# A change to a kernel

A Trainium2 kernel in raw Bass. Each change is traced through the code before it is run; then its result is given, and at the end why.

## The inputs

From the reference program:

~~~python
D_MODEL = 2048
BATCH = 1
SEQ = 512
DEPTH = 2
DEC_BATCH = 8
DEC_SEQ = 1
PAST_LEN = 512
PAGE_SIZE = 128
N_A = DEPTH // 2
N_B = DEPTH - N_A
D_POOL = D_MODEL
POOL_WINDOWS = (2, 4, 8, 16)
N_POOL_GROUPS = len(POOL_WINDOWS)
POOL_GROUP = D_POOL // N_POOL_GROUPS
POOL_BUF = max(POOL_WINDOWS) - 1
HEAD_DIM = 128
N_HEADS = D_MODEL // HEAD_DIM
N_KV = 4
GROUP_REP = N_HEADS // N_KV
D_ATT = N_HEADS * HEAD_DIM
D_KV = N_KV * HEAD_DIM
N_BRANCH = 3
CMP_LEN = 32
CMP_STRIDE = 16
SLC_BLOCK = 64
N_SEL = 8
WINDOW = 512
N_BUCKETS = 32
MAX_DISTANCE = 128
Q_BLOCK = 32
RMS_EPS = 1e-6
SCALE = HEAD_DIM ** -0.5
NEG_INF = -1e30
FORCE_SCORE = 1e9
kernel_name = 'yoco_pool_nsa_decode_step'
~~~

The reference program's inputs, by name, type and shape:

~~~text
x_prompt: float32 [1, 512, 2048]
x_sample: float32 [8, 1, 2048]
state_pool: float32 [1, 8, 15, 2048]
cache_k_cmp: float32 [40, 128, 4, 128]
cache_v_cmp: float32 [40, 128, 4, 128]
cache_k_slc: float32 [40, 128, 4, 128]
cache_v_slc: float32 [40, 128, 4, 128]
state_k_win: float32 [8, 512, 4, 128]
state_v_win: float32 [8, 512, 4, 128]
page_table: int32 [8, 4]
c_prompt: float32 [1, 2048]
c_sample: float32 [8, 2048]
g_norm: float32 [2, 2048]
w_ada: float32 [2, 2048, 6144]
b_ada: float32 [2, 6144]
w_in_a: float32 [1, 2048, 4096]
w_grp: float32 [1, 4, 512, 512]
pool_scale: float32 [1, 2048]
w_out_a: float32 [1, 2048, 2048]
g_kv: float32 [2048]
w_kv: float32 [2048, 3072]
pe_k: float32 [32, 128]
w_ck1: float32 [4096, 128]
w_ck2: float32 [128, 128]
pe_v: float32 [32, 128]
w_cv1: float32 [4096, 128]
w_cv2: float32 [128, 128]
rel_bias: float32 [32, 16]
w_in_b: float32 [1, 2048, 8240]
w_out_b: float32 [1, 2048, 2048]
g_final: float32 [2048]
~~~

## The kernel

This version passes the check below. Parts that the changes do not touch are left out, as marked.

~~~python
from contextlib import ExitStack
import numpy as np
import concourse.bass as bass
from concourse import mybir
F32 = mybir.dt.float32
F32R = mybir.dt.float32r
I32 = mybir.dt.int32
ALU = mybir.AluOpType
ACT = mybir.ActivationFunctionType
AX = mybir.AxisListType
P = 128
DM = 2048
KT = DM // P
TP, TS = 512, 8
T = TP + TS
HT = T // 2
# ... lines 17 to 86 left out
            self.base, self.n = self.start + i * self.per, 0
            body(i)
            assert self.n == self.per
    def ended(self, turns):
        self.base, self.n = self.start + turns * self.per, 0
def looped(eng, own, turns, body, head=1, tail=0):
    for i in range(head):
        own.turn(i, body)
    if turns > head + tail:
        with eng.Fori(head, turns - tail) as i:
            own.turn(i, body)
    for i in range(turns - tail, turns):
        own.turn(i, body)
    own.ended(turns)
Q_U, Q_Z, Q_MIX, Q_OA, Q_KV, Q_G, Q_P, Q_H, Q_OB = 0, 8, 16, 18, 26, 38, 39, 67, 83
D_U, D_Z, D_MIX, D_OA, D_KV, D_G, D_H, D_OB = 0, 8, 16, 24, 32, 44, 45, 61
Q_END = 91
P_0 = 4 * Q_P
N_PAIR, N_PROD = 16, 7
assert P_0 + N_PAIR * N_PROD == 4 * Q_H
# ... lines 107 to 113 stand in the diff
def ada_tile_at(n):
    s, r = divmod(n, SEC)
    if n < N_FIRST:
        return s, r // KT, r % KT, n % RING0, n // RING0 + 1
    return s, r // KT, r % KT, RING0 + (n - N_FIRST) % RING, (n - N_FIRST) // RING + 1
TILES = [0, 5, 5, 5, 5, 6, 5, 5, 6, 5, 5, 6, 6, 0, 0, 0]
def tiles_of_set(n):
    return range(sum(TILES[:n]), sum(TILES[:n + 1]))
def rows_of_set(n):
    return range(2 * n, 2 * n + 2) if n < 10 else range(0)
def bias_of_set(n):
    return {10: range(0, 3), 11: range(3, 6)}.get(n, range(0))
def squares_of_set(n):
# ... lines 127 to 137 stand in the diff
    A = ins
    (y_prompt, y_sample, pool_p, k_cmp_p, v_cmp_p, k_slc_p, v_slc_p, k_win_p, v_win_p,
     pool_s, k_cmp_s, v_cmp_s, k_slc_s, v_slc_s, k_win_s, v_win_s) = outs
    with ExitStack() as ctx:
        def sem(name):
            return ctx.enter_context(nc.semaphore(name))
        def dram(name, shape):
            return nc.dram_tensor(name, shape, F32, kind="Internal").ap()
        BASE = 16512
        cursor = [BASE]
        def place(name, shape, dt=F32):
            n = int(np.prod(shape[1:])) * 4
            t = nc.alloc_sbuf_tensor_at(name, list(shape), dt, offset=cursor[0])
            cursor[0] += (n + 31) // 32 * 32
            return t
        RAW = [place(f"raw{i}", [P, 4, 256]) for i in range(4)]
        HI = [place(f"w_hi{i}", [P, 4, 256], F32R) for i in range(2)]
        LO = [place(f"w_lo{i}", [P, 4, 256], F32R) for i in range(2)]
        CON = place("consts", [P, NCONST])
        MODT = place("modT", [P, 2 * ML, NC])
# ... lines 158 to 168 left out
        X = place("x", [P, KT, T])
# ... lines 170 to 278 left out
        P1C = place("product1_copy", [P, HT])
        P5C = place("product5_copy", [P, HT])
# ... lines 281 to 285 left out
        RB = [place(f"block{i}", [P, 8, P]) for i in range(5)]
# ... lines 287 to 298 left out
        U2 = place("u2", [P, HT])
# ... lines 300 to 364 left out
        S = [bank(f"work{i}") for i in range(3)]
# ... lines 366 to 381 left out
        hi_ready = sem("hi_ready")
        lo_ready = sem("lo_ready")
        w_used = sem("w_used")
# ... lines 385 to 391 left out
        dve_set = sem("dve_set")
# ... lines 393 to 395 left out
        s_cz = sem("pool_zeros")
# ... lines 397 to 410 left out
        h_ready = sem("h_ready")
# ... lines 412 to 439 left out
        cw1 = sem("hidden_done")
# ... lines 441 to 447 left out
        t_sums = sem("t_sums_ready")
        s_sum = sem("s_sums_ready")
# ... lines 450 to 491 left out
        def halves(ap):
            return [ap[:, 0:HT], ap[:, HT:T]]
# ... lines 494 to 505 left out
        def _(sp):
            o = Own(sp, None)
            def load(q, j, src, n=256):
                wait(sp, lo_ready, 4 * q + j - 3)
                sp.dma_start(RAW[j][:, :, 0:n], src).then_inc(raw_full[j], 16)
# ... lines 511 to 570 left out
            for j in range(4):
                sp.wait_ge(lo_ready, 4 * (Q_G - 1) + j + 1)
                w_c1(W1P, 0, s_cwp, j, 4)
            sp.wait_ge(w_used, 4 * Q_G - 1)
            w_c1(W1P, 1, s_cwp, 0, 4)
            w_c1(W1P, 1, s_cwp, 2, 4)
            sp.wait_ge(w_used, 4 * Q_G)
            w_c1(W1P, 1, s_cwp, 1, 4)
            w_c1(W1P, 1, s_cwp, 3, 4)
            for n in range(25, 30):
                sp.wait_ge(tm_ready, n + 1)
                rows = P if n < 29 else TS
                dst = kv_out_p[5][(n - 25) * P:(n - 24) * P] if n < 29 else kv_out_s[5]
                sp.dma_start(dst, TM[n % 4][0:rows, :]).then_inc(tm_last[min(n - 25, 1)], 16)
            sp.wait_ge(cw1, 17)
            for j in range(4):
                load(Q_G, j, cols(w_b, j, 4 * DM, 48), 48)
            def block_load(q, role, k0, c0):
                at = (q % 2) * DM + (q // 2) * 256 + c0
                sp.dma_start(RB[role][:, :, :], w_b.rearrange("(k p) n -> p k n", p=P)[:, k0:k0 + 8, at:at + P]).then_inc(raw_full[role], 16)
# ... lines 591 to 609 stand in the diff
                    pair_store(q - 1, 0)
            def head_tables(i, hh):
                wait(sp, a_done, 6 * i + (hh - 1))
                h = lambda w: w[bass.ds(i, 1)] if not isinstance(i, int) else w[i:i + 1]
                src = h(pair_scr[0])[:, :, TP * hh:TP * hh + TP].rearrange("o p n -> (o p) n")
                sp.dma_start(QS[:, hh, :], src).then_inc(head_in[hh], 16)
                wait(sp, negm, 6 * i + (hh - 1))
                at = 2 * i + hh
                src = (b_scr[bass.ds(at, 1)] if not isinstance(at, int) else b_scr[at:at + 1]).rearrange("o p n -> (o p) n")
                sp.dma_start(BH[:, hh, :], src).then_inc(head_in[hh], 16)
            def heads(i):
# ... lines 621 to 627 stand in the diff
                        sp.wait_ge(s_bscr, 16 * (NH // 4))
                        for c in range(2):
                            sp.wait_ge(st_out[c], 16 * (N_PAIR - 1))
                    if k == 2 and not first:
                        head_tables(i, 0)
                    if k == 3:
                        if first:
                            head_tables(i, 0)
                        head_tables(i, 1)
                    if k == 3 and first:
                        pair_store(N_PAIR - 1, 1)
                        pair_store(N_PAIR - 1, 0)
                        for c in range(2):
                            sp.wait_ge(st_out[c], 16 * N_PAIR)
            looped(sp, o, N_TURN, heads)
            page_of = [[sp.value_load(PTAB[0:1, bass.ds(b * NPG + t, 1)], min_val=0, max_val=A["cache_k_slc"].shape[0] - 1)
                        for t in range(NPG)] for b in range(TS)]
            def sample_set(n):
                i, b, kind = n % NSET, n % TS, n // TS
                if n < 5:
                    sp.wait_ge(w_used, 4 * (Q_OB - 1) + (1, 1, 2, 3, 4)[n])
                elif n < NSET:
                    sp.wait_ge(c_done, 48)
                    sp.wait_ge(dve_set, SET_HEADS)
# ... lines 652 to 682 left out
        def _(pool):
# ... lines 684 to 696 left out
            nc.gpsimd.memset(CTF[:, :, :], 0.0).then_inc(s_cz, 1)
            nc.gpsimd.memset(PEZ[:, :, :, :], 0.0).then_inc(s_cz, 1)
# ... lines 699 to 703 left out
            def apply(a):
                l = a
                for k in range(KT):
                    pool.wait_ge(tn_ready, KT * a + k + 1)
                    wait(pool, h_ready, 2 * KT * a + k - 2)
                    tn, hf = TN[k % 2][:, TP:T], (X[:, k, :] if a else HF[k % 3])[:, TP:T]
# ... lines 710 to 733 left out
            for c in range(4):
                pool.wait_ge(w_used, 4 * (Q_U + c + 1) + 2)
                pool.dma_start(x_scr[:, 4 * c * T:4 * (c + 1) * T], flat(X[:, 4 * c:4 * c + 4, :])).then_inc(s_x0, 16)
# ... lines 737 to 743 left out
            for g, w in enumerate(WINDOWS):
                for k in range(4 * g, 4 * g + 4):
# ... lines 746 to 755 left out
                    last = nc.gpsimd.tensor_tensor(u, s_[:, 16:16 + TP], u, ALU.subtract)
# ... lines 757 to 761 left out
            for c in range(4):
                pool.wait_ge(acc_free, 2 * (D_MIX + 2 * c + 2))
                pool.dma_start(flat(X[:, 4 * c:4 * c + 4, :]), x_scr[:, 4 * c * T:4 * (c + 1) * T]).then_inc(s_x1[c], 16)
# ... lines 765 to 768 left out
                               bass.AP(tensor=g_scr.tensor, offset=at, ap=[[0, TS], [2 * GLEN, REP], [1, 513]])).then_inc(s_bds, 16)
            for n in range(NH // 4):
                pool.wait_ge(w_used, 4 * Q_OA + 8 + 4 * n)
                pool.dma_start(b_scr[4 * n:4 * n + 4], bass.AP(tensor=g_scr.tensor, offset=4 * n * 2 * GLEN + P,
                                                               ap=[[2 * GLEN, 4], [-1, P], [1, 512]])).then_inc(s_bscr, 16)
            def kv_rows(i):
                for t in range(5):
                    n = 5 * i + t
                    if n < 2 * TS:
                        c, b = divmod(n, TS)
                        pool.dma_start((k_win_s, v_win_s)[c][b, 0:TP - 1], A[("state_k_win", "state_v_win")[c]][b, 1:TP]).then_inc(s_copy, 16)
                    pool.wait_ge(tm_ready, n + 1)
                    rows = P if t < NT else TS
                    dst = kv_out_p[i][t * P:(t + 1) * P] if t < NT else kv_out_s[i]
                    if i < 2 and t < NT:
                        dst = kv_out_p[i].rearrange("(n l) c -> l n c", l=CS_)[4 * t:4 * t + 4]
                    pool.dma_start(dst, TM[n % 4][0:rows, :]).then_inc(tm_out[n % 4], 16)
            pool.wait_ge(h_ready, 2 * KT)
            pool.dma_start(x_scr, flat(X[:, :, :])).then_inc(s_xs, 16)
            for i in range(5):
                kv_rows(i)
# ... lines 790 to 804 stand in the diff
                for i in range(2):
                    pool.wait_ge(s_co[kv][i], 16 * 4)
            for s in range(4):
                pool.wait_ge(tm_out[s], 16 * len([n for n in range(25) if n % 4 == s]))
            for i in range(2):
                pool.wait_ge(tm_last[i], 16 * (1, 4)[i])
            def gates_out():
                pool.wait_ge(acc_free, 2 * (D_G + 1))
                for br in range(NBR):
                    for g in range(NKV):
                        pool.dma_start(bass.AP(tensor=gd_scr.tensor, offset=br * P + g * 32, ap=[[1, REP], [4, TS]]),
                                       GF[br * NH + g * REP:br * NH + g * REP + REP, TP:T],
                                       allow_slow_non_contiguous=True).then_inc(s_gd, 16)
                pool.wait_ge(s_gd, 16 * 12)
            gates_out()
            pool.wait_ge(s_vcp, 16)
            def group_of(i):
                return i // 2
            def v_load(i):
                g = group_of(i)
# ... lines 825 to 839 left out
            pool.wait_ge(st_out[0], 16 * (N_PAIR - 1))
            pool.wait_ge(st_out[1], 16 * (N_PAIR - 1))
            z_load(0)
            pool.wait_ge(st_added, 5 * (N_PAIR - 1) + 4)
            vc_load(0)
            def heads(i):
                first, last_turn = isinstance(i, int) and i == 0, isinstance(i, int) and i == N_TURN - 1
                for u in range(6):
# ... lines 848 to 864 left out
                    if u == 2 and first:
                        for c in range(2):
                            pool.wait_ge(st_out[c], 16 * N_PAIR)
                        pool.wait_ge(st_added, 5 * N_PAIR)
                        pool.dma_start(KCS[:, :, :], kcs_scr.rearrange("b p n -> p b n")).then_inc(s_cin[0], 16)
                    if u == 3 and not last_turn:
# ... lines 871 to 876 left out
            nc.gpsimd.memset(PX[:, :], 0.0).then_inc(s_cz, 1)
# ... lines 878 to 882 left out
            for n in range(2 * TS):
# ... lines 884 to 887 left out
                if n == 2:
                    pool.wait_ge(dve_set, SET_HEADS)
# ... lines 890 to 900 left out
            pool.dma_start(flat(X[:, :, :]), x_scr).then_inc(s_xb, 16)
# ... lines 902 to 905 left out
        def _(act):
            o = Own(act, None)
            def hi(q, j, fewer=0):
                act.wait_ge(raw_full[j], 16 * (q + (1 - fewer)))
                wait(act, w_used, 4 * q + j - 1)
                n = P if isinstance(q, int) and q == Q_G else 256
                nc.scalar.activation(HI[j % 2][:, :, 0:n], RAW[j][:, :, 0:n], ACT.Copy).then_inc(hi_ready, 1)
# ... lines 913 to 916 left out
            def square(r, k, slot):
# ... lines 918 to 921 left out
                nc.scalar.activation(to[:, :], dyn(X, k).rearrange("p o t -> p (o t)"), ACT.Square).then_inc(sq_ready, 1)
# ... lines 923 to 925 left out
            def rms(r):
                act.wait_ge(stat_done, r + 1)
                bank, to = (S, RMS) if r else (D, RSTD)
                for half in range(2):
                    last = nc.scalar.activation(to[:, half * HT:(half + 1) * HT], bank[half][:, 0:HT], ACT.Sqrt,
                                                scale=1.0 / DM, bias=CON[:, C_EPS:C_EPS + 1])
                last.then_inc(rms_ready, 1)
            def hidden(n, kv, out, bank=2):
                act.wait_ge(cw1, n + 1)
                wait(act, cw2, n - 1)
                nc.scalar.activation(out[kv][:, :], (S[2] if bank == 2 else D[3])[:, 0:NKV * NCMP], ACT.Silu, bias=PEC[:, kv:kv + 1]).then_inc(csr, 1)
            def pages_out(n, slot, used=None):
                if used is None:
                    wait(act, cw1, n - 1)
# ... lines 940 to 967 left out
            def apply(a):
                l = a
                for k in range(KT + 1):
                    if k < KT:
                        act.wait_ge(tn_ready, KT * a + k + 1)
                        wait(act, h_ready, 2 * KT * a + k - 2)
                        nc.scalar.activation((X[:, k, :] if a else HF[k % 3])[:, 0:TP], TN[k % 2][:, 0:TP], ACT.Identity,
                                             scale=AMOD[:, l, k, 0:1], bias=MODT[:, ML * l + k, 0:1]).then_inc(hf_ready, 1)
                    if k and a < 2:
                        act.wait_ge(hf_ready, KT * a + k)
                        act.wait_ge(hfs_ready, KT * a + k)
                        if a == 1:
                            act.wait_ge(w_used, 4 * (Q_G - 1) + (k - 1) // 4 + 1)
                        nc.scalar.activation(HH[:, k - 1, :], X[:, k - 1, :] if a else HF[(k - 1) % 3][:, :], ACT.Copy).then_inc(hhi_ready, 1)
# ... lines 982 to 987 left out
                    if a == 1 and k == 2:
                        hi(Q_G - 1, 3)
# ... lines 990 to 996 left out
            def evac(dst, mm):
                for half, h in enumerate(halves(dst)):
                    last = nc.scalar.activation(h, D[2 * mm + half][:, 0:HT], ACT.Copy)
# ... lines 1000 to 1015 left out
            def z_pairs(i):
# ... lines 1017 to 1023 left out
                for mm in range(2):
                    dense_tile(Q_Z + i, D_Z + i, mm)
                    for half, h in enumerate(halves(dyn(ZS, 2 * i + mm).rearrange("p o t -> p (o t)"))):
                        last = nc.scalar.activation(h, D[2 * mm + half][:, 0:HT], ACT.Silu)
# ... lines 1028 to 1057 left out
            def kv_hi(k):
                act.wait_ge(w_used, 4 * (Q_OA + 7) + k // 4 + 1)
                act.wait_ge(acc_free, 2 * D_OA + k + 1)
                nc.scalar.activation(HH[:, k, :], X[:, k, :], ACT.Copy, scale=vec(2, k)).then_inc(hhi_ready, 1)
# ... lines 1062 to 1070 left out
            for k in range(8, 12):
                kv_hi(k)
            hi(Q_KV, 1)
            for k in range(12, 14):
                kv_hi(k)
            squares(1, 7)
            for k in range(14, 16):
                kv_hi(k)
            hi(Q_KV, 2)
            rms(1)
            hi(Q_KV, 3)
            hi(Q_KV + 1, 0)
            def kv_pair(i):
                for qq, j in ahead(Q_KV + i):
                    if not (i == 11 and j in (0, 3)):
                        hi(qq, j)
            for i in range(1, 12):
                kv_pair(i)
            act.wait_ge(amod, 2)
            act.wait_ge(s_xs, 16)
# ... lines 1091 to 1097 stand in the diff
                    for s in range(4):
                        act.wait_ge(tm_out[s], 16 * len([m for m in range(25) if m % 4 == s]))
                    for s in range(2):
                        act.wait_ge(tm_last[s], 16 * (1, 4)[s])
                else:
                    act.wait_ge(t_sums, (1, 3, 4, 2)[n])
                k0, at = ((0, 0), (8, HT), (8, 0), (0, HT))[n]
                nc.scalar.activation(TH[:, k0:k0 + 8, at:at + HT], X[:, k0:k0 + 8, at:at + HT], ACT.Copy).then_inc(hhi_ready, 1)
            def block_hi(p):
                q, s = divmod(p, N_PROD)
                if s in (S_P1, S_P4, S_P2):
                    act.wait_ge(raw_full[PROD_ROLE[s]], 16 * (Q_P + q + 1))
                else:
                    act.wait_ge(s_sum, 4 * q + {S_P5: 1, S_P6: 2, S_P7: 3, S_P3: 4}[s])
                act.wait_ge(w_used, P_0 + max(p - 2, 0 if p else -4))
                nc.scalar.activation(HB[slot_of(p)][:, :, :], RB[PROD_ROLE[s]][:, :, :], ACT.Copy).then_inc(hi_ready, 1)
            def shaped(q):
                return dict(func=ACT.Silu) if q % 2 else dict(func=ACT.Copy, scale=SCALE)
            def pair_out(q, c):
                act.wait_ge(st_added, 5 * q + (5, 4)[c])
                at = (HT, 0)[c]
# ... lines 1119 to 1122 left out
            hi(Q_G, 0)
            hi(Q_G, 1)
            hi(Q_G, 2)
            t_hi(0)
            hi(Q_G, 3)
# ... lines 1128 to 1130 left out
            act.wait_ge(w_used, 4 * (Q_G + 1))
            for half in range(2):
                last = nc.scalar.activation(GF[:, half * HT:(half + 1) * HT], D[2 + half][0:48, 0:HT], ACT.Sigmoid)
# ... lines 1134 to 1136 left out
            for p in range(N_PROD * N_PAIR):
                q, s = divmod(p, N_PROD)
                if s in (S_P1, S_P5):
                    act.wait_ge(w_used, P_0 + p + 1)
                    wait(act, st_added, 5 * (q - 1) + 4)
                    nc.scalar.activation((P1C, P5C)[s][:, :], D[s][:, 0:HT], ACT.Copy).then_inc(st_copied, 1)
                    if s == S_P1 and q:
                        pair_out(q - 1, 0)
                elif s == S_P2:
                    if q == N_PAIR - 1:
                        hi(Q_H, 0, FEWER)
                    act.wait_ge(w_used, P_0 + p + 1)
# ... lines 1149 to 1151 left out
                    nc.scalar.activation(STG[0][:, 0:HT], D[0][:, 0:HT], **shaped(q)).then_inc(st_copied, 1)
                    pair_out(q, 1)
                if p + 3 < N_PROD * N_PAIR:
# ... lines 1155 to 1157 left out
            pair_out(N_PAIR - 1, 0)
# ... lines 1159 to 1179 left out
                        last = nc.scalar.activation(PTH[:, at:at + w], S[b][:, 0:w], ACT.Copy)
                        last.then_inc(pt_ready, 1)
            def z_out(i, b, mm):
                dense_tile(Q_H + 2 * i + b, D_H + 2 * i + b, mm)
                wait(act, y_add, 4 * i)
                for half in range(2):
                    nc.scalar.activation(ZB[:, b + 1, mm, half * HT:(half + 1) * HT], D[2 * mm + half][:, 0:HT], ACT.Silu)
                to = dyn(SZD[:, b + 1], 2 * i + mm).rearrange("p o b -> p (o b)")
                nc.scalar.activation(to, D[2 * mm + 1][:, TP - HT:HT], ACT.Silu).then_inc(acc_free, 1)
            def heads(i):
                first, last_turn = isinstance(i, int) and i == 0, isinstance(i, int) and i == N_TURN - 1
                def quarters(ks):
                    for k in ks:
                        hi(Q_H + 2 * i + k // 4, k % 4, FEWER)
                for u in range(6):
                    if u == 1:
                        act.wait_ge(vcg_in, 16 * (i + 1))
                        nc.scalar.activation(VCGH[:, :], VCG[:, :], ACT.Copy).then_inc(vh_ready, 1)
                    if u == 3:
                        act.wait_ge(vg_in, 32 * (i + 1))
# ... lines 1200 to 1206 stand in the diff
                            z_out(i, 0, 0)
# ... lines 1208 to 1217 stand in the diff
                    turned(i, 7)
                    z_out(i, 1, 0)
                    z_out(i, 1, 1)
            looped(act, o, N_TURN, heads, 1, 1)
            nc.scalar.activation(STAT[:, 14:15], CON[:, 0:1], ACT.Exp)
            def exp_sample(n):
                act.wait_ge(sd_step, n + 1)
                src = (SC[:, :], SD[1][:, :], SD[0][:, :])[n]
                nc.scalar.activation(src, src, ACT.Exp, bias=SST[:, n:n + 1], accum_out=SST[:, 4 + n:5 + n]).then_inc(sd_exp, 1)
            def rows_out(n):
                wait(act, dsc, n - 1)
                for g in (1, 3):
                    act.wait_ge(ctr, 64 + 4 * n + g + 1)
                    nc.scalar.activation(RT_T[n % 2][:, g, :], S[(4 * n + g) % 3][:, :], ACT.Copy).then_inc(ctre[1], 1)
            for n in range(2 * TS):
                rows_out(n)
                if n == 8:
                    exp_sample(0)
                if n == 12:
                    exp_sample(1)
# ... lines 1238 to 1259 left out
        def _(dve):
            o = Own(dve, own["dve"])
            V = nc.vector
            def lo(q, j):
                dve.wait_ge(hi_ready, 4 * q + j + 1)
                n = P if isinstance(q, int) and q == Q_G else 256
                V.tensor_tensor(LO[j % 2][:, :, 0:n], RAW[j][:, :, 0:n], HI[j % 2][:, :, 0:n].bitcast(F32), ALU.subtract).then_inc(lo_ready, 1)
            V.memset(RELA[32:33, :], NEG).then_inc(dve_set, 1)
            def x_turned(g):
# ... lines 1269 to 1271 left out
                V.tensor_copy(X[:, 4 * k4:4 * k4 + 4, t * P:t * P + n],
# ... lines 1273 to 1316 left out
            def pages_out(n, slot, used=None):
                if used is None:
                    wait(dve, cw1, n - 1)
# ... lines 1320 to 1334 left out
            dve.wait_ge(s_cz, 2)
# ... lines 1336 to 1359 left out
            def apply(a):
                for k in range(KT + 2):
                    if k < KT:
# ... lines 1363 to 1365 left out
                        V.tensor_tensor(TN[k % 2][:, :], X[:, k, :], RSTD[:, :], ALU.mult).then_inc(tn_ready, 1)
                    if k >= 2:
                        dve.wait_ge(hhi_ready, 2 * KT * a + k - 1)
                        V.tensor_tensor(HL[:, k - 2, :], X[:, k - 2, :] if a else HF[(k - 2) % 3][:, :], HH[:, k - 2, :].bitcast(F32),
                                        ALU.subtract).then_inc(h_ready, 1)
                    if a == 0 and k == 3:
                        compress_out(13)
                    if a == 0 and k == 7:
                        dve.wait_ge(cw1, 16)
# ... lines 1375 to 1380 left out
                    if a == 1 and k == 2:
                        lo(Q_G - 1, 3)
# ... lines 1383 to 1386 left out
                    if a == 1 and k == 11:
                        dve.wait_ge(h_ready, 2 * KT + 8)
                        V.tensor_tensor(X[:, 0:8, 0:HT], X[:, 0:8, HT:T], X[:, 0:8, 0:HT], ALU.subtract).then_inc(t_sums, 1)
# ... lines 1390 to 1392 left out
            def los(q0, n):
                def body(i):
                    for q, j in ahead(q0 + i):
                        if not (q0 == Q_G - 2 and i == 1 and j == 0):
# ... lines 1397 to 1412 left out
            for g, w in enumerate(WINDOWS):
# ... lines 1414 to 1416 left out
                last = V.scalar_tensor_tensor(out=us, in0=STMP[:, :, :], scalar=1.0 / w, in1=us, op0=ALU.mult, op1=ALU.subtract)
# ... lines 1418 to 1421 left out
            def pooled_lo(g):
                dve.wait_ge(s_ph, g + 1)
                V.tensor_tensor(PLO[g % 2][:, :, :], Y[:, 4 * g:4 * g + 4, :], PHI[g % 2][:, :, :].bitcast(F32), ALU.subtract).then_inc(s_pl, 1)
            def y_lo(n, k):
                dve.wait_ge(ys_hi, KT * n + k + 1)
                V.tensor_tensor(HL[:, k, :], Y[:, k, :], HH[:, k, :].bitcast(F32), ALU.subtract).then_inc(ys, 1)
# ... lines 1428 to 1430 left out
            for n in range(8):
# ... lines 1432 to 1436 left out
                for mm in range(2):
# ... lines 1438 to 1442 left out
                    for half, h in enumerate(halves(Y[:, m, :])):
                        last = V.scalar_tensor_tensor(out=h, in0=D[2 * mm + half][:, 0:HT], scalar=vec(4, m),
# ... lines 1445 to 1451 left out
            def resid(l, q0, d0):
                def body(i, last=None):
# ... lines 1454 to 1464 left out
                    for mm in range(2):
# ... lines 1466 to 1470 left out
                        x = dyn(X, m).rearrange("p o t -> p (o t)")
                        gate = dyn(MODT, m + ML * l + 2 * KT).rearrange("p o n -> p (o n)")
                        a, b = D[2 * mm], D[2 * mm + 1]
                        V.scalar_tensor_tensor(out=x[:, 0:HT], in0=a[:, 0:HT], scalar=gate[:, 0:1], in1=x[:, 0:HT], op0=ALU.mult, op1=ALU.add)
                        V.scalar_tensor_tensor(out=x[:, HT:TP], in0=b[:, 0:TP - HT], scalar=gate[:, 0:1], in1=x[:, HT:TP], op0=ALU.mult, op1=ALU.add)
                        dve.wait_ge(acc_free, 2 * (d0 + i) + mm - 1)
                        o(V.tensor_tensor(RT[mm][:, :], b[:, TP - HT:HT], gate[:, 1:NC], ALU.mult))
# ... lines 1478 to 1482 left out
            def kv_lo(k):
                dve.wait_ge(hhi_ready, KT + k + 1)
                V.scalar_tensor_tensor(out=HL[:, k, :], in0=X[:, k, :], scalar=vec(2, k), in1=HH[:, k, :].bitcast(F32),
                                       op0=ALU.mult, op1=ALU.subtract).then_inc(h_ready, 1)
# ... lines 1487 to 1498 left out
            def kv_out(i, pp, dst):
                q, d = Q_KV + 2 * i + pp, D_KV + 2 * i + pp
                for mm in range(2):
# ... lines 1502 to 1505 left out
                    for half in range(2):
                        at = slice(half * HT, (half + 1) * HT)
                        row = dst[:, 2 * pp + mm, :]
                        if i >= 2:
                            last = V.tensor_tensor(row[:, at], D[2 * mm + half][:, 0:HT], RSTD[:, at], ALU.mult)
                            continue
                        for a, b in (((0, 256), (256, 260)), ((260, 272), (272, TP), (TP, T)))[half]:
                            got, rs = D[2 * mm + half][:, a - half * HT:b - half * HT], RSTD[:, a:b]
# ... lines 1514 to 1522 left out
                    last.then_inc(acc_free, 1)
            def token_rows(n):
                rows = P if n % 5 < NT else TS
                dve.wait_ge(kv_tr, n + 1)
                if n == 29:
                    dve.wait_ge(tm_last[0], 16)
                elif n >= 4:
                    dve.wait_ge(tm_out[n % 4], 16 * (n // 4))
                V.tensor_copy(TM[n % 4][0:rows, :], S[n % 2][0:rows, :]).then_inc(tm_ready, 1)
            for i, src in enumerate((KCF, VCF, KS, VF, KW, VF)):
                if i == 5:
                    dve.wait_ge(kv_tr, 20)
                for pp in range(2):
                    q = Q_KV + 2 * i + pp
                    for qq, j in ahead(q):
                        if not (q == Q_KV and j == 1 or q == Q_G - 1 and j in (0, 3)):
                            lo(qq, j)
                        if q == Q_KV and j == 2:
                            rstd(1)
                        if i and (pp == 0 or j == 1):
                            token_rows(5 * (i - 1) + (4 if pp else (j - 1) % 4))
# ... lines 1544 to 1553 stand in the diff
            compress_out(17)
            def block_lo(p):
                q, s = divmod(p, N_PROD)
                dve.wait_ge(hi_ready, P_0 + p + 1)
                V.tensor_tensor(LB[slot_of(p)][:, :, :], RB[PROD_ROLE[s]][:, :, :], HB[slot_of(p)][:, :, :].bitcast(F32),
                                ALU.subtract).then_inc(lo_ready, 1)
            def t_lo(n):
                dve.wait_ge(hhi_ready, 3 * KT + n + 1)
                if n < 2:
                    dve.wait_ge(t_sums, 3 + n)
                k0, at = ((0, 0), (8, HT), (8, 0), (0, HT))[n]
                V.tensor_tensor(TL[:, k0:k0 + 8, at:at + HT], X[:, k0:k0 + 8, at:at + HT], TH[:, k0:k0 + 8, at:at + HT].bitcast(F32),
                                ALU.subtract).then_inc(h_ready, 1)
            def sum_s1(q):
                for role in (R_A21, R_A22):
                    dve.wait_ge(raw_full[role], 16 * (Q_P + q + 1))
                if q == 0:
                    dve.wait_ge(w_used, 4 * Q_G + 3)
                wait(dve, s_sum, 4 * q)
                V.tensor_tensor(RB[R_S][:, :, :], RB[R_A21][:, :, :], RB[R_A22][:, :, :], ALU.add).then_inc(s_sum, 1)
            def sum_s2(q):
                dve.wait_ge(raw_full[R_A11], 16 * (Q_P + q + 1))
# ... lines 1576 to 1582 stand in the diff
                V.tensor_tensor(RB[R_A12][:, :, :], RB[R_A12][:, :, :], RB[R_S][:, :, :], ALU.subtract).then_inc(s_sum, 1)
            def block_out(q, s):
                dve.wait_ge(w_used, P_0 + N_PROD * q + s + 1)
                if s == S_P6:
                    dve.wait_ge(st_copied, 3 * q + 1)
                    V.tensor_tensor(U2[:, :], D[3][:, 0:HT], P1C[:, :], ALU.add).then_inc(st_added, 1)
                elif s == S_P7:
                    dve.wait_ge(st_copied, 3 * q + 2)
                    V.tensor_tensor(P1C[:, :], D[3][:, 0:HT], P1C[:, :], ALU.add).then_inc(st_added, 1)
                    if q == 0:
                        dve.wait_ge(s_gd, 16 * 12)
                        dve.wait_ge(g_tr, 1)
                    wait(dve, st_out[1], 16 * q)
                    dve.wait_ge(st_added, 5 * q + 2)
                    V.scalar_tensor_tensor(out=STG[1][:, 0:HT], in0=D[2][:, 0:HT], scalar=-1.0, in1=P1C[:, :],
                                           op0=ALU.mult, op1=ALU.add).then_inc(st_added, 1)
                    V.tensor_tensor(STG[1][:, HT:T], P5C[:, :], P1C[:, :], ALU.add).then_inc(st_added, 1)
# ... lines 1600 to 1612 stand in the diff
                q, s = divmod(p, N_PROD)
                if s in (S_P6, S_P7, S_P3):
                    block_out(q, s)
                if p + 3 < N_PROD * N_PAIR:
                    block_lo(p + 3)
                    ahead_q, r = divmod(p + 3, N_PROD)
                    if r == S_P5:
                        sum_s2(ahead_q)
                        sum_s3(ahead_q)
                    elif r == S_P2:
                        sum_s4(ahead_q)
                    elif r == S_P3 and ahead_q + 1 < N_PAIR:
                        sum_s1(ahead_q + 1)
                elif p == N_PROD * N_PAIR - 2:
                    lo(Q_H, 0)
                if p == 0:
                    t_lo(2)
                    sum_s3(0)
                    t_lo(3)
                elif p == 1:
                    dve.wait_ge(g_tr, 1)
                    V.tensor_copy(flat(GT[:, :, :]), S[0][:, 0:NT * 48]).then_inc(dve_set, 1)
            dve.wait_ge(dve_set, SET_GATES)
            W_AT = [0, 1, 3, 6]
            def softmax(i, u):
# ... lines 1638 to 1642 left out
                if u < 2:
# ... lines 1644 to 1649 left out
                    o(V.tensor_reduce(STAT[:, 0:4], pr, AX.X, ALU.max))
                    V.tensor_tensor(pr, pr, STAT[:, 0:4].unsqueeze(2).broadcast_to([P, NT, NCMP]), ALU.subtract).then_inc(negm, 1)
# ... lines 1652 to 1661 left out
            def factor(i, u):
                n, br, hh = 6 * i + u, u // 2, u % 2
                dve.wait_ge(e_done, n + 1)
                if u < 2:
                    o(V.tensor_reduce(STAT[:, 4:8], PR[u % 2][:, 0:NT * NCMP].rearrange("p (t n) -> p t n", n=NCMP), AX.X, ALU.add))
# ... lines 1667 to 1675 left out
            def turned(i, u):
# ... lines 1677 to 1679 left out
                if um < 2:
                    dve.wait_ge(pt_ready, before + 1)
                    V.tensor_tensor(PTL[0:NCMP, 0:512], S[0][0:NCMP, :], PTH[0:NCMP, 0:512].bitcast(F32), ALU.subtract).then_inc(pt2_ready, 1)
                    return
                for b, at, w in ((0, 0, 512), (1, 512, 384), (2, 896, 256)):
                    dve.wait_ge(pt_ready, before + b + 1)
                    last = V.tensor_tensor(PTL[:, at:at + w], S[b][:, 0:w], PTH[:, at:at + w].bitcast(F32), ALU.subtract)
# ... lines 1687 to 1696 left out
                    dve.wait_ge(zb_in, 16 * (i + 1))
                    V.tensor_tensor(y, O[:, :], z, ALU.mult).then_inc(o_used, 1)
                    return
                dve.wait_ge(acc_free, 2 * (D_H + 2 * i + (br - 1 - 2 * back)) + hh + 1)
                V.tensor_tensor(z, O[:, :], z, ALU.mult).then_inc(o_used, 1)
                dve.wait_ge(o_used, m + 1)
                if br == 2:
                    dve.wait_ge(y_add, 4 * i + (hh + 1 - 4 * back))
                V.tensor_tensor(y, y, z, ALU.add).then_inc(y_add, 1)
            def heads(i):
                first, last_turn = isinstance(i, int) and i == 0, isinstance(i, int) and i == N_TURN - 1
                def quarters(ks):
                    for k in ks:
                        lo(Q_H + 2 * i + k // 4, k % 4)
                for u in range(6):
                    if u == 1:
                        dve.wait_ge(vh_ready, 2 * i + 1)
                        V.tensor_tensor(VCGL[:, :], VCG[:, :], VCGH[:, :].bitcast(F32), ALU.subtract)
                    if u == 3:
                        dve.wait_ge(vh_ready, 2 * i + 2)
# ... lines 1717 to 1729 stand in the diff
                    turned(i, 6)
                    quarters((7,))
                    turned(i, 7)
                    weighed(i, 6)
                    weighed(i, 7)
# ... lines 1735 to 1741 stand in the diff
                    dve.wait_ge(ctr, 64 + 4 * n + g + 1)
                    V.tensor_copy(RT_T[n % 2][:, g, :], S[(4 * n + g) % 3][:, :]).then_inc(ctre[0], 1)
            def compressed(part):
                if part == 0:
                    dve.wait_ge(dsc, TS)
                    o(V.tensor_tensor(SC[:, :], D[3][:, 0:NCMP], BD[:, CL - 1:CL + CS_ * (NCMP - 1):CS_], ALU.add))
                    o(V.tensor_reduce(SST[:, 0:1], SC[:, :], AX.X, ALU.max))
                    V.tensor_scalar(SST[:, 0:1], SST[:, 0:1], -1.0, None, ALU.mult).then_inc(sd_step, 1)
                elif part == 1:
                    dve.wait_ge(sd_exp, 1)
                    o(V.reciprocal(SST[:, 8:9], SST[:, 4:5]))
                    o(V.tensor_scalar(SC[:, :], SC[:, :], SST[:, 8:9], None, ALU.mult))
                    for g in range(NKV):
                        last = V.tensor_copy(PX[32 * g:32 * g + 32, NCMP * g:NCMP * g + NCMP], SC[32 * g:32 * g + 32, :])
                    last.then_inc(sd_ev, 1)
                elif part == 2:
                    dve.wait_ge(sd_pe, 1)
                    V.tensor_copy(PTC[:, :], D[3][0:NKV * NCMP, P:2 * P]).then_inc(sd_ev, 1)
                    V.tensor_scalar(PX[:, :], PX[:, :], GD[:, 0:1], None, ALU.mult).then_inc(sd_ev, 1)
                elif part == 3:
# ... lines 1762 to 1764 left out
                elif part == 4:
# ... lines 1766 to 1768 left out
                    o(V.tensor_reduce(SST[:, 12:13], DRP[:, 0, :], AX.X, ALU.min))
                    o(V.tensor_scalar(DRP[:, 1, :], DRP[:, 0, :], SST[:, 12:13], None, ALU.is_equal))
                    o(V.tensor_tensor(DRP[:, 1, :], DRP[:, 1, :], CON[:, C_IOTA:C_IOTA + 7], ALU.mult))
                    o(V.tensor_reduce(SST[:, 13:14], DRP[:, 1, :], AX.X, ALU.max))
# ... lines 1773 to 1785 left out
            def greatest(br):
                o(V.tensor_reduce(SST[:, 2 - br:3 - br], SD[br][:, :], AX.X, ALU.max))
# ... lines 1788 to 1877 left out
        def _(pe):
# ... lines 1879 to 1913 left out
            def bias_rows(n):
                pe.wait_ge(s_rel, 32)
                pe.wait_ge(dve_set, SET_NEG)
# ... lines 1917 to 1920 left out
            def stat(r):
# ... lines 1922 to 1928 left out
                for half in range(2):
                    last = mm_(((S if r else D)[half])[:, 0:HT], ones, (SUM if r else SUM0)[:, half * HT:(half + 1) * HT], start=True, stop=True)
# ... lines 1931 to 1937 left out
            def hidden(n, kv, src, w1, by_residue=True, bank=2, between=None):
# ... lines 1939 to 1948 left out
                last.then_inc(cw1, 1)
# ... lines 1950 to 2018 left out
            def products(out, slot, kk, mm, hi_src, lo_src, k, first, end, n=P):
                cols_ = slice(mm * P, mm * P + n)
                for part, src in ((HI, hi_src), (HI, lo_src), (LO, hi_src)):
                    for half in range(2):
                        last = mm_(out[half][0:n, 0:HT], part[slot][:, kk, cols_], src[:, k, half * HT:(half + 1) * HT],
                                   start=(first and part is HI and src is hi_src), stop=(end and part is LO))
                return last
            def quad(q, d, j, ready=None, between=None):
                pe.wait_ge(lo_ready, 4 * q + j + 1)
# ... lines 2028 to 2055 left out
            pairs_mods(Q_U, D_U, N_FIRST, (h_ready, 0), {4: 2})
# ... lines 2057 to 2072 left out
            for n in range(8):
# ... lines 2074 to 2076 left out
                pe.wait_ge(lo_ready, 4 * Q_MIX + n + 1)
# ... lines 2078 to 2100 left out
            for q in range(12):
                for j in range(4):
                    n = 5 * (q // 2 - 1) + 4 * (q % 2) + j
                    beside = q >= 2 and (q % 2 == 0 or j == 0)
                    quad(Q_KV + q, D_KV + q, j, (h_ready, KT) if q == 0 else None, (lambda: kv_turn(n)) if beside else None)
# ... lines 2106 to 2115 left out
            for j in range(4):
                pe.wait_ge(lo_ready, 4 * Q_G + j + 1)
                pe.wait_ge(h_ready, 2 * KT + 4 * (j + 1))
# ... lines 2119 to 2129 left out
            def block_product(q, s):
                p = N_PROD * q + s
                pe.wait_ge(lo_ready, P_0 + p + 1)
                if q == 0 and s in (S_P5, S_P6, S_P4, S_P7):
                    pe.wait_ge(h_ready, 3 * KT + s)
# ... lines 2135 to 2140 left out
                elif s == S_P4:
                    wait(pe, st_added, 5 * (q - 1) + 3)
                elif s == S_P7:
# ... lines 2144 to 2149 left out
                k0, at = ((0, 0), (0, 0), (8, HT), (8, 0), (0, HT), (8, 0), (8, HT))[s]
                b_hi, b_lo = (HH, HL) if s in (S_P1, S_P2, S_P3) else (TH, TL)
                begin = s in (S_P1, S_P5, S_P6, S_P4)
                for kk in range(8):
                    for part, w, b in ((0, HB, b_hi), (1, HB, b_lo), (2, LB, b_hi)):
                        last = mm_(out[:, 0:HT], w[slot_of(p)][:, kk, :], b[:, k0 + kk, at:at + HT],
                                   start=(begin and kk == 0 and part == 0), stop=(kk == 7 and part == 2), skip_group_check=True)
                last.then_inc(w_used, 1)
            for q in range(N_PAIR):
                for s in range(N_PROD):
# ... lines 2160 to 2162 left out
            pe.wait_ge(dve_set, SET_GATES)
            pe.wait_ge(st_copied, 3 * N_PAIR)
            pe.wait_ge(st_added, 5 * N_PAIR)
            def half_quad(q, d, j, mm):
                if mm == 0:
                    pe.wait_ge(lo_ready, 4 * q + j + 1)
# ... lines 2169 to 2306 left out
            for n in range(2 * TS):
                if n + 1 < 2 * TS:
                    turn_set(n + 1)
                if n == TS:
                    pe.wait_ge(dve_set, SET_HEADS)
# ... lines 2312 to 2336 left out
            def y_turn(n):
# ... lines 2338 to 2342 left out
                for k in range(4):
                    last = tr(to[0:rows, P * k:P * k + P], X[:, 4 * k4 + k, t * P:t * P + rows], ident)
# ... lines 2345 to 2369 left out
~~~

## The check

Each version is built for the chip and then run in the instruction-level simulator with its race detector on. The run must end, and the outputs must be finite and agree with the reference within bounds. A version can fail by a data race, a semaphore race, a deadlock, NaN or inf, wrong values, a read of memory that it has not written, or a refusal by the build. The simulator fills memory that was never written with NaN and refuses most reads of bytes that still belong to an earlier tile.

## Change 1, to the kernel above

~~~diff
--- before.py
+++ after.py
@@ -107,7 +107,7 @@
 FEWER = Q_H - Q_P - N_PAIR
 S_P1, S_P5, S_P6, S_P4, S_P7, S_P2, S_P3 = range(N_PROD)
 R_A11, R_A21, R_A22, R_A12, R_S = range(5)
-PROD_ROLE = (R_A11, R_S, R_S, R_A22, R_A21, R_A12, R_A12)
+PROD_ROLE = (R_A11, R_S, R_S, R_A22, R_A11, R_A12, R_A12)
 N_SEC, SEC = 6, 32
 N_FIRST = 2 * SEC
 RING0, RING = 8, 4
@@ -127,11 +127,14 @@
     return {10: range(0, 3), 11: range(3, 6), 12: range(6, 8)}.get(n, range(0))
 def slot_of(p):
     return (p + 2) % 3
-MID = {0: (1,), 3: (5,)}
-LATE = {0: (2,), 1: (3,), 2: (4,), 3: (6,), 4: (7,), 5: (8,)}
+HI_FIRST = {0: (1,), 2: (4,), 3: (5,), 5: (8,)}
+HI_LAST = {0: (2,), 1: (3,), 3: (6,), 4: (7,)}
+LO_FIRST = {0: (1,), 2: (3,), 3: (5,), 5: (7,)}
+LO_NEXT = {2: (4,), 5: (8,)}
+LO_LAST = {0: (2,), 3: (6,)}
 FIRST_HALF = (0, 3, 5, 8, 11, 13, 16)
 N_TURN = 8
-SET_NEG, SET_PAD, SET_GATES, SET_HEADS = 1, 2, 3, 4
+SET_NEG, SET_GATES, SET_HEADS = 1, 2, 3
 def ahead(q):
     return [(q, 1), (q, 2), (q, 3), (q + 1, 0)]
 def build(nc, ins, outs):
@@ -591,19 +594,25 @@
             def pair_store(q, c):
                 sp.wait_ge(st_post, 2 * q + 2 - c)
                 sp.dma_start(pair_scr[q % 2][q // 2][:, TP * c:TP * c + TP], STG[c][:, 0:TP]).then_inc(st_out[c], 16)
+            sp.wait_ge(lo_ready, 4 * Q_G + 1)
+            block_load(0, R_A11, 0, 0)
             for q in range(N_PAIR):
-                sp.wait_ge(lo_ready, 4 * Q_G + 1)
+                if q == 0:
+                    sp.wait_ge(lo_ready, 4 * Q_G + 2)
                 wait(sp, s_sum, 4 * (q - 1) + 3)
-                block_load(q, R_A11, 0, 0)
+                block_load(q, R_A21, 0, P)
                 if q == 0:
                     sp.wait_ge(lo_ready, 4 * Q_G + 3)
-                sp.wait_ge(lo_ready, P_0 + N_PROD * (q - 1) + S_P4 + 1)
+                else:
+                    sp.wait_ge(lo_ready, P_0 + N_PROD * (q - 1) + S_P4 + 1)
                 block_load(q, R_A22, 8, P)
-                sp.wait_ge(lo_ready, P_0 + N_PROD * (q - 1) + S_P7 + 1)
-                block_load(q, R_A21, 0, P)
+                if q:
+                    sp.wait_ge(lo_ready, P_0 + N_PROD * (q - 1) + S_P7 + 1)
+                    block_load(q, R_A11, 0, 0)
                 if q == 0:
                     sp.wait_ge(lo_ready, 4 * Q_G + 4)
-                sp.wait_ge(lo_ready, P_0 + N_PROD * (q - 1) + S_P3 + 1)
+                else:
+                    sp.wait_ge(lo_ready, P_0 + N_PROD * (q - 1) + S_P3 + 1)
                 block_load(q, R_A12, 8, 0)
                 if 0 < q:
                     pair_store(q - 1, 1)
@@ -621,7 +630,7 @@
                 first = isinstance(i, int) and i == 0
                 for k in range(8):
                     if first and k == 0:
-                        sp.wait_ge(s_sum, 4 * N_PAIR - 1)
+                        sp.wait_ge(lo_ready, P_0 + N_PROD * (N_PAIR - 1) + S_P7 + 1)
                     load(Q_H + 2 * i + k // 4, k % 4, cols(w_b, k % 4, (2 + k // 4) * DM + i * 256))
                     if k == 3 and first:
                         sp.wait_ge(w_used, 4 * Q_H - 2)
@@ -790,15 +799,10 @@
             pool.wait_ge(amod, 2)
             pool.wait_ge(s_xs, 16)
             apply(1)
-            pool.wait_ge(t_sums, 1)
-            pool.wait_ge(h_ready, 3 * KT)
-            b21, b22 = X[:, 8:KT, 0:HT], X[:, 8:KT, HT:T]
-            t1, t3 = X[:, 0:8, 0:HT], X[:, 0:8, HT:T]
-            nc.gpsimd.tensor_tensor(t3, b22, t3, ALU.subtract).then_inc(t_sums, 1)
-            pool.wait_ge(t_sums, 2)
-            nc.gpsimd.tensor_tensor(b22, b22, t1, ALU.subtract).then_inc(t_sums, 1)
-            pool.wait_ge(t_sums, 3)
-            nc.gpsimd.tensor_tensor(b21, b22, b21, ALU.subtract).then_inc(t_sums, 1)
+            pool.wait_ge(cw1, 17)
+            for j in range(4):
+                last = nc.gpsimd.memset(RAW[j][:, :, 48:P], 0.0)
+            last.then_inc(s_cz, 1)
             pool.wait_ge(cout, 18)
             pool.dma_start(vc_scr, VCP[:, :, :].rearrange("p g d -> p (g d)")).then_inc(s_vcp, 16)
             for kv in range(2):
@@ -1091,7 +1095,7 @@
             apply(1)
             hidden(16, 0, CSILP)
             hidden(17, 1, CSILP, 3)
-            act.wait_ge(dve_set, SET_PAD)
+            act.wait_ge(s_cz, 3)
             def t_hi(n):
                 if n == 0:
                     act.wait_ge(t_sums, 1)
@@ -1200,7 +1204,7 @@
                         nc.scalar.activation(VGH[:, :, :, :], VG[:, :, 0:NT - 1, :], ACT.Copy).then_inc(vh_ready, 1)
                     if not first or u >= 2:
                         turned(i, u)
-                    quarters((u + 1,) if last_turn else MID.get(u, ()))
+                    quarters((u + 1,) if last_turn else HI_FIRST.get(u, ()))
                     exps(i, u)
                     if last_turn:
                         if u == 3:
@@ -1208,10 +1212,9 @@
                             z_out(i, 0, 1)
                     elif u in (2, 5):
                         z_out(i, u // 3, 0)
-                        quarters(LATE[u])
                         z_out(i, u // 3, 1)
                     else:
-                        quarters(LATE[u])
+                        quarters(HI_LAST[u])
                 if last_turn:
                     turned(i, 6)
                     quarters((7,))
@@ -1544,10 +1547,6 @@
                     if q < Q_G - 1:
                         kv_out(i, pp, src)
             apply(1)
-            dve.wait_ge(cw1, 17)
-            for j in range(4):
-                last = V.memset(RAW[j][:, :, 48:P], 0.0)
-            last.then_inc(dve_set, 1)
             compress_out(16)
             lo(Q_G, 0)
             lo(Q_G, 1)
@@ -1576,7 +1575,7 @@
                 dve.wait_ge(lo_ready, P_0 + N_PROD * q + S_P5 + 1)
                 V.tensor_tensor(RB[R_S][:, :, :], RB[R_S][:, :, :], RB[R_A11][:, :, :], ALU.subtract).then_inc(s_sum, 1)
             def sum_s3(q):
-                V.tensor_tensor(RB[R_A21][:, :, :], RB[R_A11][:, :, :], RB[R_A21][:, :, :], ALU.subtract).then_inc(s_sum, 1)
+                V.tensor_tensor(RB[R_A11][:, :, :], RB[R_A11][:, :, :], RB[R_A21][:, :, :], ALU.subtract).then_inc(s_sum, 1)
             def sum_s4(q):
                 dve.wait_ge(s_sum, 4 * q + 3)
                 dve.wait_ge(lo_ready, P_0 + N_PROD * q + S_P2 + 1)
@@ -1600,13 +1599,21 @@
                 else:
                     wait(dve, st_out[0], 16 * q)
                     V.tensor_tensor(STG[0][:, HT:T], D[1][:, 0:HT], U2[:, :], ALU.add).then_inc(st_added, 1)
+            dve.wait_ge(h_ready, 3 * KT)
+            b21, b22 = X[:, 8:KT, 0:HT], X[:, 8:KT, HT:T]
+            t1, t3 = X[:, 0:8, 0:HT], X[:, 0:8, HT:T]
+            V.tensor_tensor(t3, b22, t3, ALU.subtract).then_inc(t_sums, 1)
             lo(Q_G, 2)
+            dve.wait_ge(t_sums, 2)
+            V.tensor_tensor(b22, b22, t1, ALU.subtract).then_inc(t_sums, 1)
             lo(Q_G, 3)
             t_lo(0)
             block_lo(0)
             sum_s1(0)
             block_lo(1)
             sum_s2(0)
+            dve.wait_ge(t_sums, 3)
+            V.tensor_tensor(b21, b22, b21, ALU.subtract).then_inc(t_sums, 1)
             t_lo(1)
             block_lo(2)
             for p in range(N_PROD * N_PAIR):
@@ -1717,13 +1724,15 @@
                         V.tensor_tensor(VGL[:, :, 0:NT - 1, :], VG[:, :, 0:NT - 1, :], VGH[:, :, :, :].bitcast(F32), ALU.subtract)
                     if not first or u >= 2:
                         turned(i, u)
-                    quarters((u + 1,) if last_turn else MID.get(u, ()))
+                    quarters((u + 1,) if last_turn else LO_FIRST.get(u, ()))
                     softmax(i, u)
+                    if not last_turn:
+                        quarters(LO_NEXT.get(u, ()))
                     if not first or u >= 2:
                         weighed(i, u)
                     factor(i, u)
                     if not last_turn:
-                        quarters(LATE[u])
+                        quarters(LO_LAST.get(u, ()))
                 if first:
                     dve.wait_ge(st_out[0], 16 * N_PAIR)
                 if last_turn:
@@ -1735,7 +1744,7 @@
             looped(dve, o, N_TURN, heads, 1, 1)
             V.memset(STAT[:, 15:16], 0.0).then_inc(dve_set, 1)
             dve.wait_ge(s_bd, 16 * 2)
-            dve.wait_ge(s_cz, 3)
+            dve.wait_ge(s_cz, 4)
             def rows_out(n):
                 wait(dve, dsc, n - 1)
                 for g in (0, 2):
~~~

### Trace

1. The diff in order.
 - `PROD_ROLE[S_P7]` goes from R_A21 to R_A11.
 - `MID`/`LATE` become `HI_FIRST`, `HI_LAST`, `LO_FIRST`, `LO_NEXT`, `LO_LAST`. SET_PAD goes, so SET_GATES = 2 and SET_HEADS = 3.
 - SP: block loads are reordered. A11(0) is hoisted, A21 follows `s_sum`, A11 follows lo(P7). The first head load waits on `lo_ready` instead of `s_sum`.
 - Pool: three `t_sums` subtractions go; the RAW pad memsets come in, counted on `s_cz`.
 - ACT: waits `s_cz` 3, and uses the new quarter tables.
 - DVE: the pad memset goes, `sum_s3` writes RB[R_A11], the three X subtractions move in, new quarter tables, `s_cz` 4.

2. Counts. Q_P = 39 gives P_0 = 156, and 156 + 112 = 268 = 4*Q_H. A11 is loaded once before the loop and then under `if q:`, so there are 16 loads. `16 * (Q_P + q + 1)` stays right for all roles.

3. Is each block free when reloaded?
 - A21 is read by S1 and S3. Its load waits `4 * (q - 1) + 3`, which is S3 of the previous pair.
 - A11 is read by hi/lo of P1, S2, S3 and hi/lo of P7. Its load waits `N_PROD * (q - 1) + S_P7 + 1`; for q = 1 that is 161, lo(P7) of pair 0, which itself waits for its hi.
 - A22 and A12 keep their old waits.
 - At the end, the head load of quarter 0 waits 156 + 105 + 5 = 266, which is lo(P7) of pair 15. The next quarter's own wait is 4*67 + 1 - 3 = 266, after S3 in DVE order.
 These reuses close.

4. Can the new SP order stall? `sum_s1(q)` is issued after block_lo(P3) of pair q-1 and needs A21(q) and A22(q). Those need S3 and lo(P4) of q-1, both earlier on DVE. A11(q) needs lo(P7) of q-1, also earlier. No cycle.

5. Right operand for P7? `block_hi` waits `s_sum` 4q+3 for S_P7 and reads RB[R_A11], which now holds A11 - A21. S2 read the raw A11 before that. Values agree with the former version if the order holds.

6. Does the order hold? The new line is `V.tensor_tensor(RB[R_A11]..., RB[R_A11]..., RB[R_A21]..., ALU.subtract)`. Formerly the destination was RB[R_A21], whose only earlier reader was S1. Now the earlier readers are hi(P1), lo(P1) and S2.
 - hi(P1) and lo(P1): `sum_s2` waits `lo_ready` up to S_P5 + 1, later than lo(P1). Closed.
 - S2: `RB[R_S] = RB[R_S] - RB[R_A11]` reads all of RB[R_A11].

7. Pair 0 by hand: `sum_s2(0)`, `t_lo(1)`, `block_lo(2)`, then at p = 0 `sum_s3(0)`. `block_lo(2)` waits for hi(P6), which waits `s_sum` 2, S2's completion. Ordered.
 Pair 1 by hand: p + 3 = 8 gives ahead_q = 1, r = S_P5. DVE issues `block_lo(8)`, `sum_s2(1)`, `sum_s3(1)`. S2 reads A11 and will raise `s_sum` to 6; S3 begins with no wait and writes the same 4096 bytes per partition. Middle pair 8 and last pair 15 (p + 3 = 106) are identical: the two are adjacent.

8. Does a queue order suffice for a read followed by a write on VectorE? The Trainium skill on VectorE says that consecutive ops with no semaphore are not safe for a read-after-write and that the drain is no visibility fence; for write-after-read it does not state a rule. The kernel shows what the check wants:
 - `sum_s2` waits `lo_ready` of P5 before writing RB[R_S], whose last reader, lo(P5), is a VectorE instruction already held behind S1's completion.
 - `sum_s4` waits lo(P2) before writing A12.
 - `sum_s1` waits `4 * q` because S4 read RB[R_S].
 - `apply(1)` at k == 11 waits `h_ready` 2*KT + 8, raised by DVE's own reads of X.
 - The new code waits `t_sums` 2 before b22 is written, after t3's read of b22.
 Each guards a VectorE write behind a VectorE read. S2 to S3 has no such guard from pair 1 on, so an unordered pair on RB[R_A11] stands.

9. Pad memset on Pool. `cw1` 17 means hidden(16) is done; W1P[0] was loaded by SP after all four `lo_ready` waits of Q_G-1, so earlier RAW readers are behind it, provided PE waits for those loads (left out). The memset covers columns 48:P and the SP load covers 0:48, disjoint. `s_cz` counts CTF 1, PEZ 2, pads 3, PX 4; ACT waits 3 before hi(Q_G), DVE waits 4. DVE reads the pads through `hi_ready`. Closed as far as printed.

10. X subtractions on DVE. t3 waits `h_ready` 48, covering its own HL reads and, through `hhi_ready`, ACT's. b22 waits 2 and b21 waits 3. `t_lo(0)` wants `t_sums` 3, reached before it; `t_lo(1)` wants 4, reached by the line before it. `t_hi(0)` wants 1. The placing of t_hi(1..3) on ACT is left out; nothing is inferred from it.

11. Quarter tables. HI order in a turn: u0 1,2; u1 3; u2 4; u3 5,6; u4 7; u5 8. `HI_LAST[u]` is indexed only for u = 0, 1, 3, 4, all present. LO order: u0 1,2; u2 3,4; u3 5,6; u5 7,8. Both ascend as `4q + j + 1` needs. lo(3) moves from the end of u1 to after `turned(i, 2)`; whether PE wants quarter 3 before those transposes is in left-out lines. ACT's z_out at u = 2 needs quarter 3, available by then.

12. `dve_set`: RELA 1, GT 2, STAT 3, matching the renamed constants. No stale SET_PAD is printed.

13. Weighing: counts, reloads and pads close. PE's place for quarters 3 and 7 is open and only possible. The S2-read against S3-write on RB[R_A11] occurs on every pair from 1 to 15, on every schedule, with no semaphore between. A data race report is forecast, with residual doubt whether the detector accepts same-queue order for this kind of pair.

Verdict before the run: it fails with a data race (chance of passing: 32 in 100).

### Result

The version passed the check. It also gave the right result on a Trainium2 chip.

## Why change 1 passed

A near version failed with a data race:

~~~text
RaceCondition: Single-core race (core 0)
READ(block0_170) without proper synchronization with prior op WRITE(raw0_49) that updates raw_full0 to 896, but this READ only waited on raw_full0 >= 880. The prior op is SDMA packets on HWDGE queue of SP (qSPDynamicHW) engines 0,1,2,3,4,5,6,7,8,9,10,11,12,13,14,15 (#522 on engine 0).
Prior Instruction I-1999 :  SP DMACopy wait:S[lo_ready]>=265 out=[dt.float32@raw0_49_set:[[1024, 128], [256, 4], [1, 256]]] in=[dt.float32@in_w_in_b_set+4096:[[8240, 128], [1054720, 4], [1, 256]]] queue=qSPDynamicHW mode=Copy oob_is_err=True cce_op=AluOpType.bypass single_packet=False ant_dge_precooked=True  update:S[raw_full0]+=16
[cut]
~~~

From that version to this one:

~~~diff
--- before.py
+++ after.py
@@ -631,5 +631,5 @@
                 for k in range(8):
                     if first and k == 0:
-                        sp.wait_ge(s_sum, 4 * N_PAIR - 1)
+                        sp.wait_ge(lo_ready, P_0 + N_PROD * (N_PAIR - 1) + S_P7 + 1)
                     load(Q_H + 2 * i + k // 4, k % 4, cols(w_b, k % 4, (2 + k // 4) * DM + i * 256))
                     if k == 3 and first:
~~~

The riskiest place is the last reuse of the first raw buffer. `PROD_ROLE` now gives S_P7 the role R_A11, so block 0 has a reader after S3: ACT's `block_hi` and then DVE's `block_lo` of P7.

For pair 15, the first head load goes to `RAW[0]`. Its own wait is 4·67 + 0 − 3 = 265, as the message prints. Since 156 + 105 + 3 + 1 = 265, that reaches only lo(P4). The new line `sp.wait_ge(lo_ready, P_0 + N_PROD * (N_PAIR - 1) + S_P7 + 1)` waits for 156 + 105 + 4 + 1 = 266, lo(P7). `block_lo` first waits `hi_ready`, so hi(P7) is covered too.

The near version kept `s_sum` 4·16 − 1 = 63, which is S3's completion. That sufficed while P7 read A21. With A11 it lets the DMA overwrite block 0 before P7's reads. Its message fits: the write raises `raw_full0` to 896 = 16·56, and the reader waited only for 880 = 16·(39 + 15 + 1). The cut message does not name the reader, but `lo_ready` 265 covers hi(P1) and lo(P1) and `s_sum` 63 covers S2 and S3, so only hi(P7) and lo(P7) are left.

The rule, from code and message: a DMA may refill a buffer only after its last compute reader is known complete, here by a count.

The trace in hindsight. The forecast was wrong. Step 8 turned "does not state a rule" for a VectorE write behind a VectorE read into a race. The new `sum_s3` reads RB[R_A11], which S2 read, and overwrites it in place. It does not read S2's output RB[R_S]. The skill pages call VectorE's queue strict FIFO and report stale data between consecutive ops only for read-after-write. They also say that a next op that is not held starts before the pipe is empty, so they do not settle the order of a read and a following write. The pass shows only that the checker does not report this pair, in which S3 reads and rewrites in place exactly what S2 read of RB[R_A11].

Step 8 also claimed that each of its supporting lines guards a VectorE write behind a VectorE read, and each does, though several cover other accesses too. `sum_s2` waits on lo(P5), which orders ACT's hi read of RB[R_S] and S1's write before S2. `sum_s4` needs S2's result and ACT's read of A12 finished. The wait for `t_sums` 2 also covers the read of t1, which an earlier VectorE op wrote. The waits in `sum_s1` and at k == 11 of `apply(1)` stand behind VectorE reads too, but a wait that is present does not by itself show that a read followed by a write needs a semaphore.

Step 3 did compute 266 as lo(P7) and closed the true risk, but did not note that `RAW[0]`'s own wait is only 265. The final weighing then passed over this as the riskiest reuse.

To carry over. When a block's role moves to another buffer, recompute the last reader of that buffer and check the final reuse by the next phase, where the load's own wait may fall one count short. A VectorE write behind a VectorE read is not the read-after-write hazard that the skill page warns of, but the pass of this in-place pair does not show that such a write needs no wait.
